# A change to a kernel

A Trainium2 kernel in raw Bass. Each change is traced through the code before it is run; then its result is given, and at the end why.

## The inputs

From the reference program:

~~~python
D_MODEL = 1024
BATCH = 1
SEQ = 256
DEPTH = 2
PLE_DIM = 256
MIX_WIDTH = D_MODEL
RET_HEAD_DIM = 128
RET_HEADS = (MIX_WIDTH // 2) // RET_HEAD_DIM
RET_WIDTH = RET_HEADS * RET_HEAD_DIM
MOBA_HEAD_DIM = 128
MOBA_HEADS = (MIX_WIDTH - RET_WIDTH) // MOBA_HEAD_DIM
MOBA_WIDTH = MOBA_HEADS * MOBA_HEAD_DIM
SPLIT_SIZES = [RET_WIDTH] * 4 + [MOBA_WIDTH] * 4
IN_WIDTH = sum(SPLIT_SIZES)
RET_CHUNK = 128
MOBA_BLOCK = 256
MOBA_TOPK = 3
MOBA_Q_CHUNK = 64
N_BUCKETS = 32
MAX_DISTANCE = 2048
ROPE_THETA = 10000.0
EPS = 1e-6
NEG_INF = -1e30
N_EVEN = (DEPTH + 1) // 2
N_ODD = DEPTH // 2
N_VRES = max(N_EVEN - 1, 0)
MIX_HALF = D_MODEL // 2
RW_WIDTH = MIX_HALF
RW_HEAD_DIM = 64
RW_HEADS = RW_WIDTH // RW_HEAD_DIM
RW_DECAY_RANK = 64
RW_ICLR_RANK = 64
RW_GATE_RANK = 128
RW_VRES_RANK = 32
RW_SHIFT_COLS = 3 * RW_WIDTH + RW_DECAY_RANK + RW_ICLR_RANK + RW_GATE_RANK
RW_LN_EPS = 64e-5
POOL_WIDTH = MIX_HALF
POOL_WINDOWS = (2, 4, 8, 16)
POOL_GROUPS = len(POOL_WINDOWS)
def setup_inputs(seed=0):
    out = dict(first_inputs(seed))
    for name, value in second_inputs(seed + 1).items():
        if name != "x":
            out[name + "_2"] = value
    return out
def setup_inputs(seed=0):
    import zlib
    import numpy as np
    out = dict(_drawn_inputs(seed))
    spreads = {}
    factors = {'ret_norm_g': 3.928,
     'q_norm_g': 8.0,
     'k_norm_g': 8.0,
     'ple_norm_g': 3.144,
     'norm_mix_g_2': 4.44,
     'norm_ffn_g_2': 4.589,
     'rw_w2_2': 5.876,
     'rw_a0_2': 5.714,
     'rw_k_k_2': 53.288,
     'rw_k_a_2': 4.792,
     'rw_ln_g_2': 59.417,
     'rw_ln_b_2': 8.0,
     'pool_scale_2': 7.602,
     'da_q_norm_2': 44.338,
     'da_k_norm_2': 21.554,
     'da_lam_q1_2': 3.786,
     'da_lam_k1_2': 4.448,
     'da_lam_q2_2': 4.761,
     'da_lam_k2_2': 3.936,
     'da_subln_2': 64.0,
     's5_a_re_2': 64.0,
     's5_a_im_2': 64.0,
     's5_log_step_2': 64.0,
     's5_b_re_2': 64.0,
     's5_b_im_2': 64.0,
     's5_c_re_2': 64.0,
     's5_c_im_2': 64.0,
     'moe_b_group_2': 8.0,
     'moe_b_expert_2': 8.0}
    for name, (base, spread) in spreads.items():
        noise = np.random.default_rng([zlib.crc32(name.encode()), seed]).standard_normal(out[name].shape)
        drawn = base * np.exp(spread * noise) if base else spread * noise
        out[name] = jnp.asarray(drawn.astype(out[name].dtype))
    for name, factor in factors.items():
        out[name] = (out[name] * factor).astype(out[name].dtype)
    return out
~~~

## The kernel

This version passes the check below. Parts that the changes do not touch are left out, as marked.

~~~python
from contextlib import ExitStack
import numpy as np
import concourse.bass as bass
from concourse import mybir
P = 128
S = 256
TT = S // P
D = 1024
KT = D // P
HALF = 512
HT = HALF // P
DEPTH = 2
PLE = 256
# ... lines 14 to 19 stand in the diff
RWH = 8
CH = 64
SG = 32
SP_ = 64
SC = 16
NPAIR = SG // 2
NE = 32
NG = 4
CAP = 32
# ... lines 29 to 46 left out
AX = mybir.AxisListType
# ... lines 48 to 52 left out
def shape_constants():
# ... lines 54 to 57 left out
    c["ones"] = np.ones((P, P))
    c["before"] = (p[:, None] < p[None, :]) * 1.0
    c["slots"] = np.tile(np.arange(CAP) + 1, (P, 2))
    c["order"] = np.tile(np.arange(NE) - NE, (P, 1))
    c["full"] = np.tile(CAP * np.arange(1, S // CAP), (P, 1))
# ... lines 63 to 70 left out
    lg = np.log1p(-np.power(2.0, -5.0 - np.arange(RH)))
    dec = np.zeros((P, RH, 3 * P))
    for h in range(RH):
        rel = t[None, :] - p[:, None]
        full = np.where(rel >= 0, np.exp(lg[h] * np.maximum(rel, 0)), 0.0) * P ** -0.5
# ... lines 76 to 104 left out
    causal = np.where(p[None, :] > p[:, None], NEG, 0.0)
# ... lines 106 to 111 left out
    where, at = {}, 0
# ... lines 113 to 132 left out
    def mark(self, ins):
        self.n += 1
        ins.then_inc(self.sem, 1)
    def wait(self, eng):
        eng.wait_ge(self.sem, self.n)
    def link(self, eng, ins):
        self.mark(ins)
        self.wait(eng)
class Program:
    def __init__(self, nc, A, out, wheres, ctx):
# ... lines 143 to 155 left out
        self.small = sb("small", [P, 512])
        self.spare = sb("spare_weights", [P, SW])[:, :]
        self.xs_flat = self.xs[:, :, :].rearrange("p a d -> p (a d)")
        self.banks = ctx.enter_context(nc.psum_tensor("banks", [P, 8 * 512], F32))
        self.ps = [self.banks[:, b * 512:(b + 1) * 512] for b in range(8)]
# ... lines 161 to 164 left out
        self.dve_steps = Steps(nc, "dve_steps")
# ... lines 166 to 169 left out
        self.turns = sb("moe_turns", [P, 1], I32)
# ... lines 171 to 189 left out
    def con(self, k):
        at, n = self.where_res[k]
        return self.res[:, at:at + n]
    def take(self, n):
        at = self.at
# ... lines 195 to 209 left out
        at = self.slot(i)
        if i:
            pe.wait_ge(self.landed[at], 16 * sum(self.slot(j) == at for j in range(1, i + 1)))
        _, k, n = self.chunks[i]
# ... lines 214 to 216 left out
def stage_norm(g, name, gain, s_gain=None):
# ... lines 218 to 220 left out
    sm = g.small
    ident = g.con("ident")
    def act(eng):
        for tt in range(TT):
            g.act_steps.mark(eng.activation(g.xs[:, tt, :], g.x[:, tt, :], ACT.Square, accum_out=sm[:, tt:tt + 1]))
        g.act_steps.wait(eng)
        eng.mul(sm[:, 2:4], sm[:, 0:2], 1.0 / D).then_inc(s_rms, 1)
        eng.wait_ge(s_rms, 2)
        eng.activation(sm[:, 6:8], sm[:, 4:6], ACT.Sqrt).then_inc(s_root, 1)
    def dve(eng):
        eng.wait_ge(s_rms, 1)
        eng.tensor_scalar(sm[:, 4:6], sm[:, 2:4], EPS, None, ALU.add).then_inc(s_rms, 1)
        eng.wait_ge(s_root, 1)
        g.dve_steps.link(eng, eng.reciprocal(sm[:, 8:10], sm[:, 6:8]))
        for tt in range(TT):
            eng.tensor_scalar(g.xs[:, tt, :], g.x[:, tt, :], sm[:, 8 + tt:9 + tt], None, ALU.mult).then_inc(s_xs, 1)
# ... lines 237 to 262 left out
        ins = pe.matmul(bank, lhsT[:, k, tt * P:(tt + 1) * P], w[:, k, n], start=(k == 0), stop=(k == k_all - 1))
# ... lines 264 to 269 left out
class TileNorm:
    def __init__(self, g, sems, bases, at, gain, banks):
        self.g, self.gain, self.banks = g, gain, banks
        sm = g.small
        self.part, self.eps_, self.root_, self.rstd = (sm[:, at + o:at + o + n] for o, n in ((0, 4), (4, 2), (6, 2), (8, 2)))
        self.s_sq, self.s_eps, self.s_rt, self.s_xs, self.s_tr, self.s_hT = \
            (Counted(sem, base) for sem, base in zip(sems, bases))
# ... lines 277 to 279 left out
    def sems(g, name):
        return [g.sem(f"{name}_{k}") for k in ("squares", "eps", "root", "xs", "transposed", "hT")]
    def squares(self, act, tt, ch, place=None):
# ... lines 283 to 295 left out
    def inverse(self, dve, tt):
        dve.wait_ge(*self.s_rt(tt + 1))
        dve.reciprocal(self.rstd[:, tt:tt + 1], self.root_[:, tt:tt + 1]).then_inc(self.s_xs.sem, 1)
# ... lines 299 to 325 left out
class FirstSems:
    PER_LAYER = (("prj", "projected", 22), ("ev", "evacuated", 4), ("pc", "p1_copied", 2), ("c11", "c11_out", 2),
# ... lines 328 to 337 left out
    def layers(g):
        at = [FirstSems() for _ in range(DEPTH)]
        sems = {k: g.sem("first_" + name) for k, name, _ in FirstSems.PER_LAYER}
        for l, q in enumerate(at):
            (q.prj, q.ev, q.pc, q.c11, q.cd, q.sl, q.ts, q.t3, q.t4, q.as_, q.u, q.rot, q.mean, q.root, q.qkn, q.qkt, q.qkT, q.s, q.sT, q.o, q.oe, q.var, q.std, q.ms, q.mb,
             q.p, q.pt, q.pT, q.mo, q.mix, q.mt, q.mT, q.y, q.x, q.e, q.ec, q.ee, q.er, q.en, q.g, q.gs, q.gu) = \
                (Counted(sems[k], l * n) for k, _, n in FirstSems.PER_LAYER)
        return at
def first_layers(g):
    nc, A, ps = g.nc, g.A, g.ps
# ... lines 348 to 350 left out
    con = {k: consts[:, at:at + n] for k, (at, n) in g.where_first.items()}
    g.at = 0
# ... lines 353 to 374 left out
    sm = g.small
# ... lines 376 to 384 left out
    by_tile = lambda ap: ap.rearrange("p (a n) -> p a n", a=TT)
    ss, qs, qr = sm[:, 16:32], sm[:, 32:48], sm[:, 48:64]
    mx, rowsum, rinv = sm[:, 64:72], sm[:, 72:80], sm[:, 80:88]
    mu, var, std, rstd = sm[:, 88:96], sm[:, 96:104], sm[:, 104:112], sm[:, 112:120]
# ... lines 389 to 403 left out
    norm_sems = TileNorm.sems(g, "first_norm")
# ... lines 405 to 436 left out
    with nc.Block() as block:
        @block.sync
        def _(sp):
# ... lines 440 to 459 left out
            for h in range(4):
                sp.wait_ge(s_rc, 1)
                sp.dma_start(scratch[h].rearrange("(r c) j -> r c j", c=4),
                             rows[32 * h:32 * h + 32, :].unsqueeze(1).to_broadcast([32, 4, 511])).then_inc(s_w, 16)
# ... lines 464 to 610 left out
        def _(dve):
            link, mark = g.dve_steps.link, g.dve_steps.mark
            TT_ = dve.tensor_tensor
            def qk_normed(q, tt):
# ... lines 615 to 622 left out
                TT_(v, v, s8.unsqueeze(2).to_broadcast([P, 8, P]), ALU.mult).then_inc(q.qkn.sem, 1)
            def rotated(q, l, b):
# ... lines 625 to 634 left out
                g.dve_steps.wait(dve)
                TT_(rqk[:, 2 * b:2 * b + 2, :], t1, t2, ALU.add).then_inc(q.rot.sem, 1)
                dve.wait_ge(*q.rot(b + 1))
            def combine(q, pair, n):
# ... lines 639 to 646 left out
                TT_(out, in0, bank, ALU.subtract if n == C21 else ALU.add).then_inc(q.cd.sem, 1)
# ... lines 648 to 665 left out
            dve.memset(table[:, :], NEG).then_inc(s_m, 1)
# ... lines 667 to 670 left out
            for tt in range(TT):
# ... lines 672 to 675 left out
                dve.tensor_scalar(spread[tt], ident, n_in[0].rstd[:, tt:tt + 1], None, ALU.mult).then_inc(s_dg, 1)
            for l in range(DEPTH):
# ... lines 678 to 681 left out
                if l == 0:
                    dve.wait_ge(s_c, 16)
                    dve.wait_ge(s_R, 1)
                    for i, name in enumerate(("cos", "sin")):
                        TT_(scaled[i], con[name], ps[3][:, 0:S], ALU.mult).then_inc(s_tb, 1)
                    dve.wait_ge(s_tb, 2)
                    dve.wait_ge(s_tab, 16)
                    dve.tensor_copy(tables, table.unsqueeze(2).to_broadcast([P, 4, 32])).then_inc(s_t, 1)
# ... lines 690 to 697 left out
                for h in range(RH):
                    dve.wait_ge(*q.s(h + 1))
                    TT_(sT[h], ps[h][:, 0:3 * P], con["decay"][:, h * 3 * P:(h + 1) * 3 * P], ALU.mult).then_inc(q.sT.sem, 1)
# ... lines 701 to 704 left out
                for h in range(RH):
# ... lines 706 to 710 left out
                    dve.tensor_scalar(mx[:, 2 * h:2 * h + 2], mu[:, 0:2], -1.0, None, ALU.mult).then_inc(q.mb.sem, 1)
# ... lines 712 to 729 left out
                for tt in range(TT):
# ... lines 731 to 737 left out
                    for h in range(RH):
# ... lines 739 to 743 left out
                        else:
                            g.dve_steps.wait(dve)
# ... lines 746 to 771 left out
                x_sum(q, X21, 4, 10, ALU.subtract).then_inc(q.x.sem, 1)
# ... lines 773 to 1051 left out
def even_layer(g, c0):
    nc, A, ps = g.nc, g.A, g.ps
    g.at = 0
# ... lines 1055 to 1070 left out
    g.at = SPLIT_AT
    n_even = sum(n for _, n in g.where_even.values())
    ec = g.take(n_even)
    con = {k: ec[:, at:at + n] for k, (at, n) in g.where_even.items()}
# ... lines 1075 to 1088 left out
    sm = g.small
# ... lines 1090 to 1100 left out
    X = flat(L)[:, 0:512]
# ... lines 1102 to 1123 left out
    s_S, s_X, s_Xc, s_dS, s_rS, s_y = (g.sem("rwkv_" + n) for n in ("state", "X", "X_added", "dS", "r_state", "y"))
# ... lines 1125 to 1128 left out
    router = Router(g, 0)
    router.s_x = s_add
# ... lines 1131 to 1134 left out
    mu_, var, std, rstd = sm[:, 160:176], sm[:, 176:192], sm[:, 192:208], sm[:, 208:224]
    byp = lambda ap: ap.rearrange("p (i q e) -> p i q e", q=2, e=64)
    with nc.Block() as block:
# ... lines 1138 to 1287 left out
        def _(dve):
            link, mark = g.dve_steps.link, g.dve_steps.mark
            TT_ = dve.tensor_tensor
            def shift(u):
# ... lines 1292 to 1301 left out
                g.dve_steps.wait(dve)
# ... lines 1303 to 1307 left out
            mark(TT_(of_heads, g.con("head64")[:, 0:P:64].unsqueeze(1).to_broadcast([P, 4, 2]),
                     r_k.unsqueeze(2).to_broadcast([P, 4, 2]), ALU.mult))
# ... lines 1310 to 1315 left out
            for n in range(4):
                mark(dve.tensor_tensor_scan(L[:, n, :], con["reset"], lw[:, n, :], 0.0, ALU.mult, ALU.add))
            g.dve_steps.wait(dve)
            TT_(lw, L, lw, ALU.subtract).then_inc(s_L, 1)
# ... lines 1320 to 1328 left out
            g.dve_steps.wait(dve)
# ... lines 1330 to 1333 left out
            g.dve_steps.wait(dve)
# ... lines 1335 to 1344 left out
            for j in range(8):
# ... lines 1346 to 1350 left out
                src, mk = of_bank(A_BANKS[j // 2] + q), mask8(con["lt" if j < 4 else "le"])
                if j // 2 == 2:
                    src = src.rearrange("p (a i) t -> p a i t", a=TT)
                    mk = con["le"].unsqueeze(1).unsqueeze(1).to_broadcast([P, TT, 4, 64])
                TT_(dst, src, mk, ALU.mult).then_inc(s_M, 1)
                if j == 1:
                    dve.wait_ge(s_M, 2)
                    dve.wait_ge(s_gc, 2)
                    for p in range(2):
                        link(dve, TT_(half(TTr, p), half(Aab, p), mask8(con["lev0"]), ALU.mult))
                        TT_(half(TTr, p), half(TTr, p), mask8(con["eye"]), ALU.add).then_inc(s_in, 1)
            def masked(lev):
                for q in range(2):
                    if lev > 1:
                        dve.wait_ge(s_Z, 2 * (lev - 2) + q + 1)
                    TT_(half(off, q), half(Aab, q), mask8(con[f"lev{lev}"]), ALU.mult).then_inc(s_off, 1)
# ... lines 1367 to 1370 left out
            b8 = lambda col, tt: col[:, 8 * tt:8 * tt + 8].unsqueeze(2).to_broadcast([P, 8, 64])
# ... lines 1372 to 1378 left out
            for lev in range(1, 6):
                if lev < 5:
                    masked(lev + 1)
                for q in range(2):
                    dve.wait_ge(s_T0c, q + 1)
                    if lev < 5:
# ... lines 1385 to 1388 left out
                        g.dve_steps.wait(dve)
# ... lines 1390 to 1396 left out
            def normed(tt):
                yt, qt = y[:, tt * HALF:(tt + 1) * HALF], ysq[:, tt * HALF:(tt + 1) * HALF]
                m8, v8, r8 = (c[:, 8 * tt:8 * tt + 8] for c in (mu_, var, rstd))
# ... lines 1400 to 1409 left out
                g.dve_steps.wait(dve)
                dve.wait_ge(s_yr, tt + 1)
                link(dve, dve.tensor_reduce(m8, h8(yt), AX.X, ALU.add))
                link(dve, dve.tensor_scalar(m8, m8, 1.0 / 64, None, ALU.mult))
                link(dve, TT_(h8(yt), h8(yt), b8(mu_, tt), ALU.subtract))
                link(dve, TT_(qt, yt, yt, ALU.mult))
                link(dve, dve.tensor_reduce(m8, h8(qt), AX.X, ALU.add))
# ... lines 1417 to 1419 left out
                link(dve, TT_(h8(yt), h8(yt), b8(rstd, tt), ALU.mult))
                link(dve, TT_(yt, yt, gn[:, tt, :], ALU.mult))
                TT_(g.mixn[:, tt, 0:HALF], yt, c1[:, tt, :], ALU.add).then_inc(s_mix, 1)
            dec = lambda c: lend.rearrange("p (a c) -> p a c", a=4)[:, :, c:c + 1].to_broadcast([P, 4, 64])
            for c in range(4):
                q0 = 64 * (c % 2)
                if c:
                    dve.wait_ge(s_X, c)
                    for q in range(2):
                        TT_(byp(X)[q0:q0 + 64, :, q, :], of_bank(q)[q0:q0 + 64, 0:4, :],
# ... lines 1430 to 1441 left out
            normed(1)
            for j in range(4):
                tt, ch = divmod(j, 2)
                w = g.x[:, tt, ch * 512:(ch + 1) * 512]
                dve.wait_ge(s_w, j + 1)
# ... lines 1447 to 1452 stand in the diff
                if j == 2:
# ... lines 1454 to 1461 stand in the diff
            def project(u):
                bank = ps[UNIT_BANK[u]]
                ch = 0 if u == 0 else (u + 1) // 2
                w = g.chunk(pe, c0 + ch)
                if u < 7:
# ... lines 1467 to 1488 left out
            for i in range(2):
                pe.matmul(bank2(ps[i]), g.con("head64"), tmp[:, 2 * i:2 * i + 2, :], start=True, stop=True).then_inc(s_ss, 1)
# ... lines 1491 to 1553 left out
            pm = con["pool"].rearrange("p (a g t) -> p a g t", a=TT, g=4)
# ... lines 1555 to 1687 left out
class S5:
    def __init__(self, g, name):
        g.at = 0
        con = {k: g.take(n) for k, (at, n) in g.where_odd.items()}
        self.con = con
# ... lines 1693 to 1697 left out
        g.at = EXTRA_AT
# ... lines 1699 to 1706 left out
        g.at = SPLIT_AT
# ... lines 1708 to 1714 left out
def s5_parameters(g, s_free):
# ... lines 1716 to 1720 left out
    def of_vector(dve):
        link = g.dve_steps.link
# ... lines 1723 to 1731 left out
        dve.tensor_reduce(v.lam[:, 0:2], lv[:, 0:2, :], AX.X, ALU.add).then_inc(s_lm, 1)
# ... lines 1733 to 1755 left out
    def of_pool(pool):
        link, mark = g.pool_steps.link, g.pool_steps.mark
        TT, TS = pool.tensor_tensor, pool.tensor_scalar
# ... lines 1759 to 1784 left out
        TT(v.frac, v.frac, kq, ALU.subtract).then_inc(s_fr, 1)
# ... lines 1786 to 1832 left out
def odd_layer(g, c0):
    nc, A, ps, v = g.nc, g.A, g.ps, g.s5
# ... lines 1835 to 1838 left out
    con, qkg, subln, lam = v.con, v.qkg, v.subln, v.lam
    sm = g.small
    g.at = ODD_SMALL
# ... lines 1842 to 1856 left out
    ss, msq, root, rstd = (sm[:, 160 + 32 * i:192 + 32 * i] for i in range(4))
    mx, rowsum, cf = (sm[:, 288 + 16 * i:304 + 16 * i] for i in range(3))
# ... lines 1859 to 1872 left out
    router = Router(g, 1)
    router.s_x = s_add
# ... lines 1875 to 1881 left out
    with nc.Block() as block:
# ... lines 1883 to 1982 left out
        def _(dve):
            link, mark = g.dve_steps.link, g.dve_steps.mark
            TT_ = dve.tensor_tensor
            link(dve, TT_(lam[:, 4:5], lam[:, 3:4], lam[:, 2:3], ALU.subtract))
# ... lines 1987 to 1996 left out
            g.dve_steps.wait(dve)
            mark(TT_(quad[0], quad[0], quad[1], ALU.add))
            dve.wait_ge(s_bur, 1)
            mark(TT_(quad[2], quad[2], quad[3], ALU.subtract))
            g.dve_steps.wait(dve)
# ... lines 2002 to 2007 left out
            g.dve_steps.wait(dve)
            TT_(x_re, quad[1], quad[3], ALU.subtract).then_inc(s_x, 1)
            TT_(x_im, quad[0], quad[2], ALU.add).then_inc(s_x, 1)
            dve.wait_ge(s_x, 2)
            for tt in range(TT):
                dve.wait_ge(s_ev, 2 * tt + 4)
                link(dve, TT_(xc, qk[:, tt, :], qk[:, tt, :], ALU.mult))
                link(dve, dve.tensor_reduce(ss[:, 16 * tt:16 * tt + 16], xc.rearrange("p (g e) -> p g e", e=DH), AX.X, ALU.add))
            dve.tensor_scalar(msq, ss, 1.0 / DH, EPS, ALU.mult, ALU.add).then_inc(s_ms, 1)
            dve.wait_ge(s_rt, 1)
            link(dve, dve.reciprocal(rstd, root))
            for tt in range(TT):
                w = qk[:, tt, :].rearrange("p (g e) -> p g e", e=DH)
                link(dve, TT_(w, w, rstd[:, 16 * tt:16 * tt + 16].unsqueeze(2).to_broadcast([P, 2 * NM, DH]), ALU.mult))
                for i in range(2):
                    wi = w[:, NM * i:NM * i + NM, :]
                    mark(TT_(wi, wi, qkg[:, DH * i:DH * i + DH].unsqueeze(1).to_broadcast([P, NM, DH]), ALU.mult))
                g.dve_steps.wait(dve)
                cs = [con[n][:, 32 * tt:32 * tt + 32].unsqueeze(1).to_broadcast([P, 4 * NM, 32]) for n in ("cos", "sin")]
# ... lines 2027 to 2031 left out
                TT_(dst[:, :, 0, :], c_[:, :, 0, :], s_[:, :, 1, :], ALU.subtract).then_inc(s_qk, 1)
                TT_(dst[:, :, 1, :], c_[:, :, 1, :], s_[:, :, 0, :], ALU.add).then_inc(s_qk, 1)
                dve.wait_ge(s_qk, 2 * tt + 2)
            def masked(h):
# ... lines 2036 to 2040 left out
                for m in range(2):
                    mark(TT_(pb[h % 2][:, m, :], ps[2 * (h % 2) + m][:, 0:W3], con["causal"], ALU.add))
                g.dve_steps.wait(dve)
                pm = pmax.rearrange("p (m a) -> p m a", m=2)
                for tt in range(TT):
                    mark(dve.tensor_reduce(pm[:, :, tt], pb[h % 2][:, :, segs[tt]], AX.X, ALU.max))
                g.dve_steps.wait(dve)
                dve.tensor_scalar(mx[:, 4 * h:4 * h + 4], pmax, -scale, None, ALU.mult).then_inc(s_mk, 1)
                dve.wait_ge(s_mk, h + 1)
            def attention(h):
# ... lines 2051 to 2058 left out
                g.dve_steps.wait(dve)
# ... lines 2060 to 2067 left out
                g.dve_steps.wait(dve)
# ... lines 2069 to 2080 left out
            link(dve, dve.tensor_reduce(oss, osq.rearrange("p (g e) -> p g e", e=P), AX.X, ALU.add))
# ... lines 2082 to 2085 left out
            link(dve, TT_(o8, o8, orstd.unsqueeze(2).to_broadcast([P, 2 * HT, P]), ALU.mult))
            dve.wait_ge(s_z, 2)
            for tt in range(TT):
                TT_(g.mixn[:, tt, 0:HALF].rearrange("p (g e) -> p g e", e=P), o8[:, HT * tt:HT * tt + HT, :],
                    subln.unsqueeze(1).to_broadcast([P, HT, P]), ALU.mult).then_inc(s_on, 1)
            for j in range(4):
                tt, ch = divmod(j, 2)
                w = g.x[:, tt, ch * 512:(ch + 1) * 512]
                dve.wait_ge(s_w, j + 1)
# ... lines 2095 to 2100 stand in the diff
                if j == 2:
# ... lines 2102 to 2109 stand in the diff
            def project(j):
                bank = ps[UNIT_BANK[j]]
                if j < 2:
                    w = g.chunk(pe, c0)
                    for i in range(2):
# ... lines 2115 to 2236 left out
            router.ranks(pe)
# ... lines 2238 to 2240 left out
class Router:
    def __init__(self, g, ly):
        n_ = f"moe{ly}_"
        self.g, self.ly = g, ly
        g.at = MOE_AT
# ... lines 2246 to 2248 left out
        at = g.at
        g.at = MOE_AT + KT
        self.wr = g.take(KT * 36).rearrange("p (k n) -> p k n", n=36)
        self.brow = g.take(36)
        self.wg = g.take(KT * 36).rearrange("p (k n) -> p k n", n=36)
# ... lines 2254 to 2261 stand in the diff
        self.Pm = g.take(TT * 2 * CAP).rearrange("p (a e j) -> p a e j", a=TT, e=2)
        self.Pr = g.take(TT * 2 * CAP).rearrange("p (a j) -> p a j", a=TT)
        self.w1 = self.Pm.rearrange("p a e j -> p a (e j)")[:, :, 0:NE]
        self.Pg = g.take(TT * 4 * CAP).rearrange("p (a h e j) -> p a h e j", a=TT, h=2, e=2)
        self.PT = g.take(S)
        xg = g.take(KT * 2 * CAP)
        self.squared = xg[:, 0:HALF]
        self.xg = xg.rearrange("p (k j) -> p k j", k=KT)
        self.hidT = g.take(4 * 2 * CAP).rearrange("p (f j) -> p f j", f=4)
        self.y = g.take(512)
        assert g.at == MOE_AT + MOE_SIZE
        self.xT_flat = g.arena[:, 0:KT * S]
# ... lines 2274 to 2285 stand in the diff
        sp.dma_start(dst, g.A["moe_weights"][self.ly, 1, j][:, part * 2048:(part + 1) * 2048])\
          .then_inc(g.moe_landed[self.ly][1][j], 16)
    def squares(self, act, tt, ch):
        half, j = slice(ch * HALF, (ch + 1) * HALF), 2 * tt + ch
        act.wait_ge(self.s_x, j + 1)
# ... lines 2291 to 2301 left out
    def exps(self, act):
        c2 = lambda at: self.g.small[:, at:at + 2]
        act.wait_ge(self.s_gd, 1)
        act.activation(self.v4, self.g4, ACT.Exp).then_inc(self.s_ex, 1)
        act.wait_ge(self.s_gd, 2)
        act.activation(c2(320), c2(318), ACT.Exp).then_inc(self.s_ex, 1)
    def scale_weights(self, dve):
        dve.wait_ge(self.par_landed, 16)
        dve.tensor_tensor(self.wg, self.wr, self.gcol.unsqueeze(2).to_broadcast([P, KT, 36]), ALU.mult).then_inc(self.s_wg, 1)
# ... lines 2311 to 2313 left out
           .then_inc(self.s_eps, 1)
    def inverse(self, dve, tt):
        dve.wait_ge(self.s_rt, tt + 1)
        self.g.dve_steps.link(dve, dve.reciprocal(self.rstd[:, tt:tt + 1], self.root_[:, tt:tt + 1]))
    def logits_out(self, dve, tt):
# ... lines 2319 to 2355 stand in the diff
        dve.wait_ge(self.s_ex, 2)
        link(dve, dve.tensor_reduce(c2(308), self.v4, AX.X, ALU.add))
        link(dve, dve.reciprocal(c2(310), c2(308)))
        link(dve, dve.tensor_scalar(c2(312), c2(320), 1.0, None, ALU.add))
        link(dve, dve.reciprocal(c2(314), c2(312)))
# ... lines 2361 to 2366 stand in the diff
        more = S // CAP - 1
        link(dve, dve.tensor_tensor(sm[:, 332:332 + more], sm[:, 330:331].to_broadcast([P, more]), g.con("full"), ALU.is_gt))
        link(dve, dve.tensor_reduce(sm[:, 340:341], sm[:, 332:332 + more], AX.X, ALU.add))
        dve.tensor_scalar(g.turns[:, :], sm[:, 340:341], 1.0, None, ALU.add).then_inc(self.s_turns, 1)
    def gates(self, dve):
        c2 = lambda at: self.g.small[:, at:at + 2]
        u2 = lambda ap: ap.unsqueeze(2).to_broadcast([P, TT, NE])
        link = self.g.dve_steps.link
        link(dve, dve.tensor_tensor(self.oh1, self.oh1, u2(c2(314)), ALU.mult))
        link(dve, dve.tensor_tensor(self.oh2, self.oh2, u2(c2(316)), ALU.mult))
        link(dve, dve.tensor_tensor(self.gate, self.oh1, self.oh2, ALU.add))
    def keep_clock(self, pe, n):
        ident = self.g.con("ident")
        for _ in range(n):
            pe.matmul(self.g.ps[7][:, 0:P], ident, ident, start=True, stop=True)
    def x_transposes(self, pe, tt, ch):
# ... lines 2383 to 2385 left out
        for kk in range(4):
            k = 4 * ch + kk
            ins = pe.transpose(self.g.ps[6 + ch][:, kk * P:(kk + 1) * P], self.g.x[:, tt, k * P:(k + 1) * P], self.g.con("ident"))
        ins.then_inc(self.s_tr, 1)
    def logits(self, pe, tt):
        pe.wait_ge(self.s_wg, 1)
        for ch in range(2):
            pe.wait_ge(self.s_xT, 2 * tt + ch + 1)
            for kk in range(4):
                k = 4 * ch + kk
                ins = pe.matmul(self.g.ps[4 + tt][:, 0:36], self.xT[:, k, tt * P:(tt + 1) * P], self.wg[:, k, :],
                                start=(k == 0), stop=(k == KT - 1))
# ... lines 2398 to 2411 stand in the diff
class Experts:
    def __init__(self, g, ly, c0, router):
        self.sync, self.scalar, self.vector, self.tensor, self.gpsimd = expert_functions(g, ly, c0, router)
def expert_functions(g, ly, c0, router):
    nc, A, ps = g.nc, g.A, g.ps
    n_ = f"moe{ly}_"
    ident = g.con("ident")
    gcol, sil, hid, gate, rankm = router.gcol, router.sil, router.hid, router.gate, router.rankm
    Pm, Pr, Pg, PT, xg, hidT, y = router.Pm, router.Pr, router.Pg, router.PT, router.xg, router.hidT, router.y
    s_pm, s_P, s_Pt, s_PTc = router.s_pm, router.s_P, router.s_Pt, router.s_PTc
    extra = g.extra
    NP = NE // 2
# ... lines 2424 to 2448 left out
    s_sub, s_add, s_eq = g.sem(n_ + "ranks_lowered"), g.sem(n_ + "added"), g.sem(n_ + "P_compared")
    s_sum = [g.sem(n_ + f"summed_{b}") for b in range(4)]
    def turns(eng):
        eng.wait_ge(router.s_turns, 1)
        return eng.value_load(g.turns[0:1, 0:1], min_val=1, max_val=S // CAP)
    b_gu, b_dn, b_x, b_t = ps[4], ps[5], ps[6], ps[7]
    if ly == 0:
        g.s5 = S5(g, n_)
        sems = (router.s_sq, router.s_eps, router.s_rt, router.s_xs, router.s_tr, router.s_xT)
        n_odd = TileNorm(g, sems, (4, 2, 2, 0, 4, 4), 0, g.s5.gcol, (0, 1))
# ... lines 2459 to 2461 left out
    def sync(sp):
# ... lines 2463 to 2493 left out
        T = turns(sp)
# ... lines 2495 to 2516 left out
    def scalar(act):
        def of_pair(n):
            act.wait_ge(s_gu, n * 4 + 4)
            act.activation(sil[0:2 * CAP, :], b_gu[0:2 * CAP, :], ACT.Silu).then_inc(s_sl, 1)
            act.wait_ge(s_Pt, n + 1)
            act.copy(PT, b_t[:, S:2 * S]).then_inc(s_PTc, 1)
            act.wait_ge(s_ht, n + 1)
            act.copy(hidT, b_t[:, 0:8 * CAP].rearrange("p (f j) -> p f j", f=4)).then_inc(s_hc, 1)
            act.wait_ge(s_dn, n + 1)
            act.copy(y, b_dn[:, :]).then_inc(s_yc, 1)
        own = 0
        if ly == 0:
            own = 6
            for n in range(own):
                of_pair(n)
# ... lines 2532 to 2537 left out
        T = turns(act)
        with act.Fori(0, T * NP - own) as i:
            of_pair(i + own)
        if ly == 0:
            act.activation(g.small[:, 410:412], router.rstd, ACT.Sqrt)
# ... lines 2543 to 2547 left out
    def vector(dve):
        slots = g.con("slots").rearrange("p (e j) -> p e j", e=2).unsqueeze(1).to_broadcast([P, TT, 2, CAP])
        of_pair = lambda ap, i: ap[:, :, bass.ds(i * 2, 2)].unsqueeze(3).to_broadcast([P, TT, 2, CAP])
        def pick(i, n):
            dve.tensor_tensor(Pm, slots, of_pair(rankm, i), ALU.is_equal).then_inc(s_eq, 1)
# ... lines 2553 to 2558 stand in the diff
                k = slice(4 * h, 4 * h + 4)
                dve.tensor_tensor(xg[:, k, :], (b_x, b_dn)[h][:, 0:256].rearrange("p (k j) -> p k j", k=4),
                                  gcol[:, k].unsqueeze(2).to_broadcast([P, 4, 2 * CAP]), ALU.mult).then_inc(s_xg, 1)
        def gathered_first():
            for quarter in range(4):
# ... lines 2564 to 2566 left out
                dve.tensor_tensor(xg[:, k, :], (b_x, b_dn)[odd][:, h * 128:h * 128 + 128].rearrange("p (k j) -> p k j", k=2),
                                  gcol[:, k].unsqueeze(2).to_broadcast([P, 2, 2 * CAP]), ALU.mult).then_inc(s_xg if odd else s_xg0, 1)
        def gated(i, n):
            dve.wait_ge(s_pm, n + 1)
            for h in range(2):
                dve.tensor_tensor(Pg[:, :, h], Pm, of_pair(gate, i), ALU.mult).then_inc(s_P, 1)
            dve.wait_ge(s_P, n * 2 + 2)
        def hidden(n):
            dve.wait_ge(s_sl, n + 1)
            dve.tensor_tensor(hid[0:2 * CAP, :], sil[0:2 * CAP, :], b_gu[2 * CAP:4 * CAP, :], ALU.mult).then_inc(s_h, 1)
        def advance(n, of_next):
            hidden(n)
# ... lines 2579 to 2585 stand in the diff
        router.gates(dve)
        gated(0, 0)
        pick(1, 1)
        router.count_turns(dve)
        if ly == 0:
            s5_of_vector(dve)
        T = turns(dve)
        with dve.Fori(0, T) as t:
            with dve.Fori(0, NP - 2) as i:
                advance(t * NP + i, i + 1)
                pick(i + 2, t * NP + (i + 2))
            advance(t * NP + (NP - 2), NP - 1)
            dve.tensor_scalar(rankm, rankm, float(-CAP), None, ALU.add).then_inc(s_sub, 1)
            dve.wait_ge(s_sub, t + 1)
            pick(0, t * NP + NP)
            advance(t * NP + (NP - 1), 0)
            pick(1, t * NP + (NP + 1))
# ... lines 2603 to 2621 left out
    def tensor(pe):
        def gather(n):
            pe.wait_ge(s_pm, n + 1)
            for k in range(KT):
                for tt in range(TT):
                    ins = pe.matmul((b_x, b_dn)[k // 4][:, k % 4 * 2 * CAP:(k % 4 + 1) * 2 * CAP], g.x[:, tt, k * P:(k + 1) * P],
                                    Pr[:, tt, :], start=(tt == 0), stop=(tt == TT - 1))
                if k % 4 == 3:
                    ins.then_inc(s_G, 1)
        def gather_first(quarter):
            if quarter == 0:
                pe.wait_ge(s_pm, 1)
            for k in (2 * quarter, 2 * quarter + 1):
                for tt in range(TT):
                    at = (quarter // 2 * 2 + k % 2) * 2 * CAP
                    ins = pe.matmul((b_x, b_dn)[quarter % 2][:, at:at + 2 * CAP], g.x[:, tt, k * P:(k + 1) * P],
                                    Pr[:, tt, :], start=(tt == 0), stop=(tt == TT - 1))
            ins.then_inc(s_G if quarter % 2 else s_G0, 1)
        def arrived(where, bank, j, rounds):
            before = (first, second)[bank]
            pe.wait_ge(landed[bank][j], rounds * (16 * len(where[j])) + 16 * (len(before[j]) - len(where[j])))
        def gate_up(quarter, where, bank, rounds):
            arrived(where, bank, quarter, rounds)
            for k in range(2):
                for which in range(2):
                    for e in range(2):
                        q = (2 * which + e) * CAP
                        ins = pe.matmul(b_gu[q:q + CAP, :], xg[:, 2 * quarter + k, e * CAP:(e + 1) * CAP],
# ... lines 2650 to 2652 left out
        def down(half, where, bank, rounds):
            arrived(where, bank, 4 + half, rounds)
            for f in range(2):
                for nh in range(2):
                    for e in range(2):
                        q = (2 * nh + e) * CAP
                        ins = pe.matmul(b_dn[q:q + CAP, :], hidT[:, 2 * half + f, e * CAP:(e + 1) * CAP],
# ... lines 2660 to 2662 left out
        def of_pair(n, where, bank, rounds, opens=False):
            for quarter in range(4):
                if opens:
                    pe.wait_ge(s_xg if quarter % 2 else s_xg0, quarter // 2 + 1)
                elif quarter % 2 == 0:
                    pe.wait_ge(s_xg, n * 2 + (quarter // 2 + 1))
                gate_up(quarter, where, bank, rounds)
                if opens and quarter < 2:
                    gather_first(quarter + 2)
            pe.wait_ge(s_P, n * 2 + 2)
            for tt in range(TT):
                ins = pe.transpose(b_t[:, S + tt * P:S + (tt + 1) * P], Pg[:, tt].rearrange("p h e j -> p (h e j)"), ident)
            ins.then_inc(s_Pt, 1)
            gather(n + 1)
            pe.wait_ge(s_h, n + 1)
            pe.wait_ge(s_PTc, n + 1)
            for f in range(4):
                turn = pe.matmul if f == 0 else pe.transpose
                ins = turn(b_t[:, f * 2 * CAP:(f + 1) * 2 * CAP], hid[0:2 * CAP, f * P:(f + 1) * P],
                           ident[0:2 * CAP, 0:2 * CAP])
            ins.then_inc(s_ht, 1)
            pe.wait_ge(s_xg, n * 2 + 4)
            pe.wait_ge(s_hc, n + 1)
            down(0, where, bank, rounds).then_inc(s_da, 1)
            down(1, where, bank, rounds).then_inc(s_dn, 1)
            pe.wait_ge(s_yc, n + 1)
            for tt in range(TT):
                for nh in range(2):
                    r = slice(nh * 2 * CAP, (nh + 1) * 2 * CAP)
                    pe.matmul(ps[2 * tt + nh][:, :], PT[r, tt * P:(tt + 1) * P], y[r, :], start=opens, stop=True,
                              skip_group_check=True).then_inc(s_sum[2 * tt + nh], 1)
        def of_last(pairs, rounds):
            for quarter in range(4):
# ... lines 2696 to 2698 left out
                if quarter < 3:
                    router.keep_clock(pe, 6)
            pe.wait_ge(s_P, pairs * 2)
            for tt in range(TT):
                ins = pe.transpose(b_t[:, S + tt * P:S + (tt + 1) * P], Pg[:, tt].rearrange("p h e j -> p (h e j)"), ident)
            ins.then_inc(s_Pt, 1)
            pe.matmul(b_x[:, 0:1], ident, ident[:, 0:1], start=True, stop=True).then_inc(s_G, 2)
            pe.wait_ge(s_PTc, pairs)
            router.keep_clock(pe, 3)
            pe.wait_ge(s_h, pairs)
            for f in range(4):
                turn = pe.matmul if f == 0 else pe.transpose
                ins = turn(b_t[:, f * 2 * CAP:(f + 1) * 2 * CAP], hid[0:2 * CAP, f * P:(f + 1) * P],
                           ident[0:2 * CAP, 0:2 * CAP])
# ... lines 2713 to 2715 left out
            router.keep_clock(pe, 4)
# ... lines 2717 to 2719 left out
            for tt in range(TT):
                for nh in range(2):
                    r = slice(nh * 2 * CAP, (nh + 1) * 2 * CAP)
# ... lines 2723 to 2726 left out
        of_pair(0, first, 0, 1, opens=True)
# ... lines 2728 to 2765 left out
def laid_out(inputs):
# ... lines 2767 to 2803 left out
    by_tile = lambda v: v.reshape(HT, 4, P)
# ... lines 2805 to 2843 left out
~~~

## The check

Each version is built for the chip and then run in the instruction-level simulator with its race detector on. The run must end, and the outputs must be finite and agree with the reference within bounds. A version can fail by a data race, a semaphore race, a deadlock, NaN or inf, wrong values, a read of memory that it has not written, or a refusal by the build. The simulator fills memory that was never written with NaN and refuses most reads of bytes that still belong to an earlier tile. The race detector takes semaphore waits and drains, with what follows from them, as order. Queue order serves between TensorE's matmuls and transposes, except in the row-tile case below; on another engine it does not order a compute instruction's write after an earlier compute instruction's read, whatever the distance. It also counts as data races, when nothing orders them, two engines on one PSUM bank and 32-partition quadrant, reads included; two matmuls from different row tiles of one tiling mode into one bank and quadrant; and two Pool instructions in which different Q7 cores both read or both write the same 16 partitions, the cores being counted from each operand's start partition. A wait on an engine's compute instruction covers its earlier compute instructions. Most reads of SBUF or PSUM bytes last written under another tensor's name are refused, padding included.

## Change 1, to the kernel above

~~~diff
--- before.py
+++ after.py
@@ -14,6 +14,7 @@
 RH = 4
 BUCKETS = 32
 NEG = -1e30
+NO_VALUE = 3e38
 EPS = 1e-6
 SUB_EPS = 1e-5
 LN_EPS = 64e-5
@@ -1447,6 +1448,7 @@
                 TT_(w, w, ps[j], ALU.add).then_inc(s_add, 1)
                 if j == 0:
                     router.scale_weights(dve)
+                    router.no_value(dve)
                     router.eps(dve, 0)
                 if j == 1:
                     router.inverse(dve, 0)
@@ -1454,8 +1456,11 @@
                     router.eps(dve, 1)
             router.logits_out(dve, 0)
             router.inverse(dve, 1)
+            router.select(dve, 0)
             router.logits_out(dve, 1)
-            router.select(dve)
+            router.select(dve, 1)
+            router.winners_of(dve)
+            router.rank(dve, 0)
             moe.vector(dve)
         @block.tensor
         def _(pe):
@@ -2095,6 +2100,7 @@
                 TT_(w, w, ps[j], ALU.add).then_inc(s_add, 1)
                 if j == 0:
                     router.scale_weights(dve)
+                    router.no_value(dve)
                     router.eps(dve, 0)
                 if j == 1:
                     router.inverse(dve, 0)
@@ -2102,8 +2108,11 @@
                     router.eps(dve, 1)
             router.logits_out(dve, 0)
             router.inverse(dve, 1)
+            router.select(dve, 0)
             router.logits_out(dve, 1)
-            router.select(dve)
+            router.select(dve, 1)
+            router.winners_of(dve)
+            router.rank(dve, 0)
             moe.vector(dve)
         @block.tensor
         def _(pe):
@@ -2254,8 +2263,8 @@
         self.lg = g.take(TT * 36).rearrange("p (a n) -> p a n", a=TT)
         ge = lambda: g.take(TT * NE).rearrange("p (a n) -> p a n", a=TT)
         gr = lambda: g.take(TT * NG).rearrange("p (a n) -> p a n", a=TT)
-        self.e1, self.oh1, self.oh2, self.sel = (ge() for _ in range(4))
-        self.oh4, self.g4, self.v4 = (gr() for _ in range(3))
+        self.e1, self.oh1, self.oh2, self.sel, self.e2 = (ge() for _ in range(5))
+        self.g4, self.v4 = (gr() for _ in range(2))
         assert g.at <= at
         g.at = at
         self.gate, self.rankm = ge(), ge()
@@ -2274,12 +2283,15 @@
         self.xT = self.xT_flat.rearrange("p (k t) -> p k t", k=KT)
         sm = g.small
         self.part, self.eps_, self.root_, self.rstd = sm[:, 240:244], sm[:, 244:246], sm[:, 246:248], sm[:, 248:250]
+        by_tile = lambda at: sm[:, at:at + TT * 8].rearrange("p (a n) -> p a n", a=TT)
+        self.best, self.winners = by_tile(432), by_tile(448)
+        self.oh4, self.gm4 = (sm[:, at:at + TT * NG].rearrange("p (a n) -> p a n", a=TT) for at in (464, 472))
         self.par_landed = g.moe_par_landed[ly]
         names = ("squares", "eps", "root", "xs", "x_transposed", "xT", "router_scaled", "logits", "logits_out", "exp_in", "exp",
-                 "selected", "ranks", "turns", "P_ungated", "P", "P_transposed", "P_copied")
+                 "winners", "selected", "ranks", "turns", "P_ungated", "P", "P_transposed", "P_copied")
         sems = [g.sem(n_ + k) for k in names]
         (self.s_sq, self.s_eps, self.s_rt, self.s_xs, self.s_tr, self.s_xT, self.s_wg, self.s_lg, self.s_lo, self.s_gd, self.s_ex,
-         self.s_sel, self.s_rk, self.s_turns, self.s_pm, self.s_P, self.s_Pt, self.s_PTc) = sems
+         self.s_win, self.s_sel, self.s_rk, self.s_turns, self.s_pm, self.s_P, self.s_Pt, self.s_PTc) = sems
         self.s_x = None
     def part_of(self, sp, j, part, dst):
         g = self.g
@@ -2319,37 +2331,46 @@
         dve.wait_ge(self.s_lg, tt + 1)
         dve.scalar_tensor_tensor(out=self.lg[:, tt, :], in0=self.g.ps[4 + tt][:, 0:36], scalar=self.rstd[:, tt:tt + 1],
                                  in1=self.brow, op0=ALU.mult, op1=ALU.add).then_inc(self.s_lo, 1)
-    def select(self, dve):
-        g, ps, sm = self.g, self.g.ps, self.g.small
-        link = g.dve_steps.link
-        c2 = lambda at: sm[:, at:at + 2]
+    def no_value(self, dve):
+        dve.memset(self.winners, NO_VALUE).then_inc(self.s_win, 1)
+    def select(self, dve, tt):
+        g, link = self.g, self.g.dve_steps.link
+        one = lambda at: g.small[:, at + tt:at + tt + 1]
+        order = g.con("order")
+        lg, e1 = self.lg[:, tt, :], self.e1[:, tt, :]
+        by_group = lambda ap: ap.rearrange("p (g e) -> p g e", g=NG)
+        dve.wait_ge(self.s_lo, tt + 1)
+        link(dve, dve.tensor_reduce(one(302), lg[:, 0:NG], AX.X, ALU.max))
+        link(dve, dve.scalar_tensor_tensor(out=self.oh4[:, tt, :], in0=lg[:, 0:NG], scalar=one(302), in1=order[:, 0:NG],
+                                           op0=ALU.is_ge, op1=ALU.mult))
+        link(dve, dve.tensor_reduce(one(300), self.oh4[:, tt, :], AX.X, ALU.min))
+        link(dve, dve.tensor_scalar(self.gm4[:, tt, :], order[:, 0:NG], one(300), NEG, ALU.not_equal, ALU.mult))
+        link(dve, dve.tensor_tensor(by_group(e1), by_group(lg[:, NG:]), self.gm4[:, tt, :].unsqueeze(2).to_broadcast([P, NG, 8]), ALU.add))
+        link(dve, dve.max(out=self.best[:, tt, :], in_=e1))
+        dve.wait_ge(self.s_win, 1)
+        link(dve, dve.tensor_copy(self.winners[:, tt, 0:2], self.best[:, tt, 0:2]))
+        link(dve, dve.match_replace(out=self.e2[:, tt, :], in_to_replace=self.winners[:, tt, :], in_values=e1, imm_value=-NO_VALUE))
+        dve.tensor_tensor(self.sel[:, tt, :], self.e2[:, tt, :], e1, ALU.not_equal).then_inc(self.s_sel, 1)
+    def winners_of(self, dve):
+        g, sm = self.g, self.g.small
+        link, mark = g.dve_steps.link, g.dve_steps.mark
         u2 = lambda ap, n: ap.unsqueeze(2).to_broadcast([P, TT, n])
-        order = lambda n: g.con("order")[:, 0:n].unsqueeze(1).to_broadcast([P, TT, n])
-        lg, e1, oh1, oh2, oh4, g4, w1, sel = self.lg, self.e1, self.oh1, self.oh2, self.oh4, self.g4, self.w1, self.sel
-        def first_max(vals, mx, n, onehot, cand):
-            link(dve, dve.tensor_reduce(mx, vals, AX.X, ALU.max))
-            link(dve, dve.tensor_tensor(onehot, vals, u2(mx, n), ALU.is_ge))
-            link(dve, dve.tensor_tensor(cand, order(n), onehot, ALU.mult))
-            link(dve, dve.tensor_reduce(c2(300), cand, AX.X, ALU.min))
-            link(dve, dve.tensor_tensor(onehot, order(n), u2(c2(300), n), ALU.is_equal))
-        dve.wait_ge(self.s_lo, TT)
-        first_max(lg[:, :, 0:NG], c2(302), NG, oh4, g4)
-        dve.tensor_tensor(g4, lg[:, :, 0:NG], u2(c2(302), NG), ALU.subtract).then_inc(self.s_gd, 1)
-        lge = lg[:, :, NG:].rearrange("p a (g e) -> p a g e", g=NG)
-        e1v = e1.rearrange("p a (g e) -> p a g e", g=NG)
-        link(dve, dve.tensor_scalar(oh4, oh4, -1.0, -NEG, ALU.add, ALU.mult))
+        dve.tensor_tensor(self.g4, self.lg[:, :, 0:NG], u2(sm[:, 302:304], NG), ALU.subtract).then_inc(self.s_gd, 1)
+        dve.tensor_tensor(sm[:, 318:320], self.best[:, :, 1], self.best[:, :, 0], ALU.subtract).then_inc(self.s_gd, 1)
+        order = g.con("order")
         for tt in range(TT):
-            g.dve_steps.mark(dve.tensor_tensor(e1v[:, tt], lge[:, tt], oh4[:, tt, :].unsqueeze(2).to_broadcast([P, NG, 8]), ALU.add))
+            mark(dve.scalar_tensor_tensor(out=self.w1[:, tt, :], in0=self.e1[:, tt, :], scalar=self.best[:, tt, 0:1], in1=order,
+                                          op0=ALU.is_ge, op1=ALU.mult))
         g.dve_steps.wait(dve)
-        first_max(e1, c2(304), NE, oh1, w1)
-        link(dve, dve.scalar_tensor_tensor(out=e1, in0=oh1, scalar=2 * NEG, in1=e1, op0=ALU.mult, op1=ALU.add))
-        first_max(e1, c2(306), NE, oh2, w1)
-        dve.tensor_tensor(sel, oh1, oh2, ALU.add).then_inc(self.s_sel, 1)
-        dve.tensor_tensor(c2(318), c2(306), c2(304), ALU.subtract).then_inc(self.s_gd, 1)
-        dve.wait_ge(self.s_sel, 1)
-        dve.wait_ge(self.s_rk, 1)
-        pr = ps[4][:, 64:64 + TT * NE].rearrange("p (a n) -> p a n", a=TT)
-        link(dve, dve.scalar_tensor_tensor(out=self.rankm, in0=pr, scalar=1.0, in1=sel, op0=ALU.add, op1=ALU.mult))
+        link(dve, dve.tensor_reduce(sm[:, 304:306], self.w1, AX.X, ALU.min))
+        link(dve, dve.tensor_tensor(self.oh1, order.unsqueeze(1).to_broadcast([P, TT, NE]), u2(sm[:, 304:306], NE), ALU.is_equal))
+        mark(dve.tensor_tensor(self.oh2, self.sel, self.oh1, ALU.subtract))
+    def rank(self, dve, tt):
+        dve.wait_ge(self.s_sel, tt + 1)
+        dve.wait_ge(self.s_rk, tt + 1)
+        pr = self.g.ps[4][:, 64 + tt * NE:64 + (tt + 1) * NE]
+        self.g.dve_steps.link(dve, dve.scalar_tensor_tensor(out=self.rankm[:, tt, :], in0=pr, scalar=1.0, in1=self.sel[:, tt, :],
+                                                            op0=ALU.add, op1=ALU.mult))
     def shares(self, dve):
         link = self.g.dve_steps.link
         c2 = lambda at: self.g.small[:, at:at + 2]
@@ -2361,6 +2382,7 @@
         link(dve, dve.tensor_tensor(c2(314), c2(314), c2(310), ALU.mult))
         link(dve, dve.tensor_tensor(c2(316), c2(314), c2(320), ALU.mult))
     def largest(self, dve):
+        dve.wait_ge(self.s_rk, TT + 1)
         self.g.dve_steps.mark(dve.tensor_reduce(self.g.small[:, 330:331], self.g.ps[4][:, 128:128 + NE], AX.X, ALU.max))
     def count_turns(self, dve):
         g, sm, link = self.g, self.g.small, self.g.dve_steps.link
@@ -2398,14 +2420,16 @@
         ins.then_inc(self.s_lg, 1)
     def ranks(self, pe):
         g, ps, sel = self.g, self.g.ps, self.sel
+        before, ones = g.con("before"), g.con("ones")
+        of_tile = lambda tt: ps[4][:, 64 + tt * NE:64 + (tt + 1) * NE]
         pe.wait_ge(self.s_xT, 4)
-        self.keep_clock(pe, 20)
-        pe.wait_ge(self.s_lo, TT)
+        pe.wait_ge(self.s_lo, 1)
         pe.wait_ge(self.s_sel, 1)
-        before, ones = g.con("before"), g.con("ones")
-        pe.matmul(ps[4][:, 64:64 + NE], before, sel[:, 0, :], start=True, stop=True)
-        pe.matmul(ps[4][:, 64 + NE:64 + 2 * NE], ones, sel[:, 0, :], start=True, stop=False)
-        pe.matmul(ps[4][:, 64 + NE:64 + 2 * NE], before, sel[:, 1, :], start=False, stop=True)
+        pe.matmul(of_tile(0), before, sel[:, 0, :], start=True, stop=True).then_inc(self.s_rk, 1)
+        pe.matmul(of_tile(1), ones, sel[:, 0, :], start=True, stop=False)
+        self.keep_clock(pe, 8)
+        pe.wait_ge(self.s_sel, TT)
+        pe.matmul(of_tile(1), before, sel[:, 1, :], start=False, stop=True).then_inc(self.s_rk, 1)
         pe.matmul(ps[4][:, 128:128 + NE], ones, sel[:, 0, :], start=True, stop=False)
         pe.matmul(ps[4][:, 128:128 + NE], ones, sel[:, 1, :], start=False, stop=True).then_inc(self.s_rk, 1)
         self.keep_clock(pe, 5)
@@ -2553,6 +2577,19 @@
             dve.wait_ge(s_eq, n + 1)
             dve.tensor_tensor(Pr, Pm.rearrange("p a e j -> p a (e j)"),
                               router.rstd.unsqueeze(2).to_broadcast([P, TT, 2 * CAP]), ALU.mult).then_inc(s_pm, 1)
+        def pick_first():
+            for tt in range(TT):
+                if tt:
+                    router.rank(dve, tt)
+                for e in range(2):
+                    ins = dve.tensor_scalar(Pr[:, tt, e * CAP:(e + 1) * CAP], g.con("slots")[:, 0:CAP], rankm[:, tt, e:e + 1],
+                                            router.rstd[:, tt:tt + 1], ALU.is_equal, ALU.mult)
+                    if tt and e:
+                        ins.then_inc(s_pm, 1)
+                    else:
+                        g.dve_steps.mark(ins)
+            dve.tensor_tensor(Pm, slots, of_pair(rankm, 0), ALU.is_equal).then_inc(s_eq, 1)
+            dve.wait_ge(s_eq, 1)
         def gathered(n):
             for h in range(2):
                 dve.wait_ge(s_G, n * 2 + (h + 1))
@@ -2579,7 +2616,7 @@
             gathered(n + 1)
             dve.wait_ge(s_Pt, n + 1)
             gated(of_next, n + 1)
-        pick(0, 0)
+        pick_first()
         router.largest(dve)
         router.shares(dve)
         gathered_first()
~~~

### Trace

1. Hunks in order.
 - Constant `NO_VALUE = 3e38` is added.
 - Even layer: `no_value` is called after `scale_weights`; `select(dve, 0)` sits before `logits_out(dve, 1)`, followed by `select(dve, 1)`, `winners_of`, `rank(dve, 0)`.
 - Odd layer: the same calls.
 - Router arena: `e2` is added and `oh4` is moved out.
 - `g.small`: `best` 432:448, `winners` 448:464, `oh4` 464:472, `gm4` 472:480. Semaphore `s_win` is new.
 - `select`, `winners_of` and `rank` replace the old `select`.
 - `largest` now waits `s_rk` at 3.
 - `ranks` on PE: bank 4 is written in stages and `s_rk` rises three times; `keep_clock` writes bank 7.
 - `pick_first` replaces `pick(0, 0)`; it touches `Pr`, `Pm`, `s_pm`, `s_eq`.

2. Arena space. Old count: 4·64 + 3·8 = 280 columns; new: 5·64 + 2·8 = 336, 56 more. From `MOE_AT + KT`: 288 + 36 + 288 + 72 + 336 = 1020 columns. The limit `at` comes from left-out lines, so the assert cannot be settled from print. If `sil` and `hid` have 512 columns each, as `hid[0:2 * CAP, f * P:(f + 1) * P]` with four f suggests for `hid`, 1020 fits in 1024. Nothing printed contradicts it.

3. `small` columns. The tensor is `[P, 512]` and the new use ends at 480. Printed users stop at 412. Within bounds; other users would be in left-out lines.

4. Is `winners` complete when `match_replace` reads all 8 values? `no_value` memsets both tiles and increments `s_win`; `select` has `dve.wait_ge(self.s_win, 1)` before copying columns 0:2, linked. Six values of 3e38 match nothing in `e1`, whose entries are logits or about -1e30. All eight columns are written under the name `small`, so no unwritten read arises.

5. Selection arithmetic. `order` is -32..-1. `oh4` is (logit ≥ max)·order, and its minimum names the first winning group. `gm4` is (order ≠ that)·-1e30, 0 for the winner. `max` yields eight sorted values, of which the first two belong to the chosen group's 8 experts. `match_replace` puts -3e38 at two places, so `sel` has two ones. -3e38 is finite in fp32. In `winners_of`, (e1 ≥ best0)·order, minimum, gives `oh1`; `oh2 = sel - oh1`. A tie of the two best still replaces two positions. Values are right.

6. DVE ordering in that code. Does `oh2` read `sel` of tile 1 before its unlinked write finishes? The write increments `s_sel` only; but `g.dve_steps.wait(dve)` after the two `w1` writes waits on later DVE instructions, which covers it. `oh2` itself is only marked; `rank`'s link covers it before `gates`. `g4` reads columns 302 and 303, written by linked reductions. `s_gd` goes to 1 for `g4`, then 2 for 318:320, matching the two waits in `exps`.

7. `pick_first`. Tile 0: two `Pr` halves, marked. Tile 1: `rank(dve, 1)`, a marked half, then the last half raises `s_pm` to 1, covering the earlier three. Two pointer scalars, both from fp32 buffers as used; the Trainium skill's page on DVE scalar operands asks for equal dtypes. `Pm` over `w1`: the reduction that read `w1` is linked. `s_eq` reaches 1 and is waited. `gated(0, 0)` then reads `Pm` ordered. Closed.

8. Can the semaphores deadlock? PE: `s_lo` ≥ 1 after `logits_out(0)`, `s_sel` ≥ 1 after `select(0)`, `s_sel` ≥ 2 after `select(1)`. DVE's waits on `s_rk` of 1, 2 and 3 come after both selections. PE never waits for `rank`. No cycle. The 8 `keep_clock` matmuls use bank 7 after `s_xT` ≥ 4.

9. Bank 4 during the ranks. PE sequence:
 - m1 `pe.matmul(of_tile(0), ...)`, columns 64:96, `s_rk` = 1;
 - m2 `pe.matmul(of_tile(1), ones, ...)`, columns 96:128, no increment;
 - 8 matmuls in bank 7;
 - `pe.wait_ge(self.s_sel, TT)`;
 - m3 into 96:128, `s_rk` = 2;
 - m4, m5 into 128:160, `s_rk` = 3.
 All are in `ps[4]`, one 2 KiB bank, on all 128 partitions.

10. DVE side. `rank(dve, 0)` does `dve.wait_ge(self.s_sel, tt + 1)` and `dve.wait_ge(self.s_rk, tt + 1)`, with tt = 0 both at 1, then reads `ps[4][:, 64:96]`. Question: is that read ordered with m2 to m5? `s_rk` ≥ 1 orders m1 only. m3 starts once `s_sel` reaches 2, which the end of `select(1)` gives, before `winners_of` and the read. So m3, m4 and m5 may run at any time beside the read: PE waits for no increment made after the read, and DVE has not waited for `s_rk` of 2 or 3. m2 is likewise unordered. Columns differ, but the bank and all four quadrants are the same.

11. Does another wait close it? Between `select(1)` and `rank(0)`, DVE waits only on its own `dve_steps`. Inside `ranks` PE waits on `s_xT`, `s_lo` and `s_sel`, none raised after the read. The old code had DVE wait for `s_rk` = 1, given by the last of its bank 4 matmuls, so the read followed them all. That cover is gone. The Trainium skill on PSUM says a TensorE write and a VectorE read in one bank and quadrant collide even at disjoint columns, and that guarding goes by bank and quadrant, not by address.

12. Second instance: `rank(dve, 1)` in `pick_first` waits `s_rk` ≥ 2, after m3, and reads 96:128 while m4 and m5 into 128:160 are unordered. `largest` waits for 3, so its read is clean. Both layers have the same pattern.

13. Weighing. Values, the DVE chain and the counts of semaphores come out sound, and the arena assert probably holds. The bank 4 pair of step 10 has no ordering edge in the printed code, in layer 0 already, and a detector that works from waits would report it whatever the timing. The forecast is a data race through a PSUM bank conflict, with a small remainder for overlap in time being needed.

Verdict before the run: it fails with a data race (chance of passing: 8 in 100).

### Result

The version failed with a data race.

~~~text
PsumBankConflict: PSUM bank conflict (core 0): DVE READ(banks) and the earlier PE WRITE(banks) both use PSUM bank 4, partitions 0-31, and nothing orders them: the earlier instruction is PE instruction #1816 and engine DVE is only synchronized with PE instructions through #1804.
Prior Instruction I-4797 :  PE Matmult out=[dt.float32@banks_set+2176:[[4096, 128], [1, 32]]] in=[dt.float32@arena_set+3696:[[17088, 128], [1, 32]], dt.float32@resident_constants_set+128:[[615, 128], [1, 128]]] start_tensor_calc=False stop_tensor_calc=True tile_size=(128, 128) tile_position=(0, 0)  update:S[moe0_ranks]++1
Current Instruction I-3334 : DVE TensorScalarPtr wait:S[moe0_ranks]>=1 out=[dt.float32@arena_set+3876:[[17088, 128], [1, 32]]] in=[dt.float32@banks_set+2112:[[4096, 128], [1, 32]], 1, dt.float32@arena_set+3664:[[17088, 128], [1, 32]]] op0=AluOpType.add reverse0=False op1=AluOpType.mult reverse1=False apply_transpose=False is_tensor_scalar_addr=False is_scalar_tensor_tensor=True is_tensor_tensor_scan=False negate_second_output=False  update:S[dve_steps]++1
~~~

## Trying a fix

Step 10 found it: PE #1816, writing `banks_set+2176`, is m5; the DVE read at `banks_set+2112`, behind `moe0_ranks` ≥ 1, is covered only through #1804, m1. Making `rank` wait for all three increments orders both reads, step 12's included, without claiming other banks.

~~~diff
--- before.py
+++ after.py
@@ -2368,5 +2368,5 @@
     def rank(self, dve, tt):
         dve.wait_ge(self.s_sel, tt + 1)
-        dve.wait_ge(self.s_rk, tt + 1)
+        dve.wait_ge(self.s_rk, TT + 1)
         pr = self.g.ps[4][:, 64 + tt * NE:64 + (tt + 1) * NE]
         self.g.dve_steps.link(dve, dve.scalar_tensor_tensor(out=self.rankm[:, tt, :], in0=pr, scalar=1.0, in1=self.sel[:, tt, :],
~~~

The third increment of `s_rk` sits on m5, the last write to bank 4 in `ranks`, so both `rank` reads follow every such write in both layers. PE needs only `s_sel` at 2, raised before `rank(dve, 0)`, so no cycle arises. Later bank 4 writes in `gate_up` wait for DVE's gathered tiles. The remaining risk is a second fault, hidden so far, in `pick_first` or in the reused columns of `small`. Chance of passing: 88 in 100.

The patched version passed the check.

The run confirms, in the simulator and not on a chip, that waiting for all three increments closes the fault; it did not test the two reads apart. The patch cures it and gives up the overlap of the `rank` reads with m2 to m5. `largest`'s wait becomes redundant. "PE needs only `s_sel` at 2" leaves out waits: `ranks` also waits for `s_xT` at 4 and `s_lo` at 1. `s_sel` reaches 2 only after both, through `logits` and `logits_out`, so the conclusion that no cycle arises stands.

## Why change 1 failed

The rule that decides the case is the check's and the Trainium skill's on PSUM: two engines on one bank and quadrant need an order, whatever the columns. Before the change only the final rank matmul raised `s_rk`, so the old `select` read after all of them. By that page a real overlap raises `PSUM_COLLISION` on a chip and can spoil the read; whether the timing would bring it about is not run.

The trace in hindsight. The forecast was right, and steps 9 to 11 decided it. The message names the last of the candidates in step 10. Two sentences are too wide: step 8's "PE never waits for `rank`" and step 10's "PE waits for no increment made after the read" hold inside `ranks` only, since `gather_first` later waits `pe.wait_ge(s_pm, 1)`, raised after `rank(dve, 1)`. That wait closes no cycle and comes too late to order the rank matmuls.

Step 2 rested on a guessed 512 columns each for `sil` and `hid`. The message bears the limit out: `sel` starts at 3664, or at 3696 for tile 1, which puts the block's start at 2788 and its end at 3808, 1020 columns; `rankm` at 3876 puts `at` at 3812, so 1024. The build passing the assert agrees.

The second instance, in step 12, is ordered in the patched version by the same line, since `rank(dve, 1)` also waits for the third increment. No run showed that instance on its own.

To carry over. When one semaphore increment at the end of a group of matmuls is split so that a consumer can read earlier, check whether any matmul after the increment that the consumer waits for writes the same PSUM bank and quadrant, even at other columns, without waiting for that read.
